# A change to a kernel

A Trainium2 kernel in Tile. Each change is traced through the code before it is run; then its result is given, and at the end why.

## The inputs

From the reference program:

~~~python
D_MODEL = 1024
BATCH = 1
SEQ = 256
DEPTH = 2
GRID_W = 64
CTX_LEN = 256
HEAD_DIM = 64
ROPE_BASE = 10000.0
RMS_EPS = 1e-6
GLA_HEADS = 4
GLA_DK = 32
GLA_DV = 64
GLA_LR = 16
GLA_NORMALIZER = 16.0
GLA_CHUNK = 64
DIFF_HEADS = 4
DIFF_HD = 64
DIFF_QB = 128
NA_HEADS = 4
NA_HD = 64
WIN_R = 8
WIN_C = 16
GLA_QK = GLA_HEADS * GLA_DK
GLA_V = GLA_HEADS * GLA_DV
DIFF_QK = DIFF_HEADS * 2 * DIFF_HD
DIFF_V = DIFF_HEADS * 2 * DIFF_HD
NA_W = NA_HEADS * NA_HD
MIX_WIDTH = GLA_V + DIFF_V + NA_W
IN_NAMES = ('gq', 'gk', 'gv', 'gg', 'gdf', 'gdb', 'dq', 'dk', 'dv', 'nq', 'nk', 'nv')
IN_SIZES = (GLA_QK, GLA_QK, GLA_V, GLA_V, GLA_LR, GLA_LR, DIFF_QK, DIFF_QK, DIFF_V, NA_W, NA_W, NA_W)
IN_COLS = sum(IN_SIZES)
FFN_DENSE = 2816
N_EXPERTS = 8
TOP_K = 2
FFN_EXPERT = 3584
N_DENSE = (DEPTH + 1) // 2
N_MOE = DEPTH // 2
kernel_name = 'hymba_gla_diff_natten_moe_prefix_dit'
_drawn_inputs = setup_inputs
def setup_inputs(seed: int = 0) -> dict:
    key = jax.random.key(seed)
    ks = jax.random.split(key, 24)
    f32 = jnp.float32
    nrm = lambda k, shape, s: jax.random.normal(k, shape, f32) * s
    D = D_MODEL
    return {
        'x': nrm(ks[0], (BATCH, SEQ, D), 1.0),
        'c': nrm(ks[1], (BATCH, D), 1.0),
        'ctx': nrm(ks[2], (BATCH, CTX_LEN, D), 1.0),
        'c_ctx': nrm(ks[3], (D,), 1.0),
        'w_mod': nrm(ks[4], (DEPTH, D, 6 * D), 0.5 * D ** -0.5),
        'b_mod': nrm(ks[5], (DEPTH, 6 * D), 0.01),
        'g_norm1': 1.0 + nrm(ks[6], (DEPTH, D), 0.1),
        'g_norm2': 1.0 + nrm(ks[7], (DEPTH, D), 0.1),
        'w_in': nrm(ks[8], (DEPTH, D, IN_COLS), D ** -0.5),
        'gla_w_dec_up': nrm(ks[9], (DEPTH, 2, GLA_LR, GLA_QK), GLA_LR ** -0.5),
        'gla_b_dec': nrm(ks[10], (DEPTH, 2, GLA_QK), 0.1),
        'gla_g_norm': 1.0 + nrm(ks[11], (DEPTH, GLA_DV), 0.1),
        'diff_lambda': nrm(ks[12], (DEPTH, 4, DIFF_HD), 0.1),
        'diff_g_norm': 1.0 + nrm(ks[13], (DEPTH, 2 * DIFF_HD), 0.1),
        'na_rpb': nrm(ks[14], (DEPTH, NA_HEADS, 2 * WIN_R - 1, 2 * WIN_C - 1), 0.1),
        'w_out': nrm(ks[15], (DEPTH, MIX_WIDTH, D), MIX_WIDTH ** -0.5),
        'w_ffn_gate': nrm(ks[16], (N_DENSE, D, FFN_DENSE), D ** -0.5),
        'w_ffn_up': nrm(ks[17], (N_DENSE, D, FFN_DENSE), D ** -0.5),
        'w_ffn_down': nrm(ks[18], (N_DENSE, FFN_DENSE, D), FFN_DENSE ** -0.5),
        'w_router': nrm(ks[19], (N_MOE, D, N_EXPERTS), D ** -0.5),
        'w_moe_gate': nrm(ks[20], (N_MOE, N_EXPERTS, D, FFN_EXPERT), D ** -0.5),
        'w_moe_up': nrm(ks[21], (N_MOE, N_EXPERTS, D, FFN_EXPERT), D ** -0.5),
        'w_moe_down': nrm(ks[22], (N_MOE, N_EXPERTS, FFN_EXPERT, D), FFN_EXPERT ** -0.5),
        'g_final': 1.0 + nrm(ks[23], (D,), 0.1),
    }
def setup_inputs(seed=0):
    import zlib
    import numpy as np
    out = dict(_drawn_inputs(seed))
    spreads = {}
    factors = {'b_mod': 3.014,
     'gla_b_dec': 6.884,
     'gla_g_norm': 3.104,
     'diff_lambda': 4.234,
     'na_rpb': 33.234}
    for name, (base, spread) in spreads.items():
        noise = np.random.default_rng([zlib.crc32(name.encode()), seed]).standard_normal(out[name].shape)
        drawn = base * np.exp(spread * noise) if base else spread * noise
        out[name] = __import__('jax').numpy.asarray(drawn.astype(out[name].dtype))
    for name, factor in factors.items():
        out[name] = (out[name] * factor).astype(out[name].dtype)
    return out
~~~

## The kernel

This version passes the check below. Parts that the changes do not touch are left out, as marked.

~~~python
import math
from contextlib import ExitStack
import numpy as np
import concourse.bass as bass
import concourse.tile as tile
from concourse import mybir
from concourse.bass import ds, ts
from concourse.masks import make_identity
from concourse._compat import with_exitstack
F32 = mybir.dt.float32
F32R = mybir.dt.float32r
U32 = mybir.dt.uint32
I32 = mybir.dt.int32
AF = mybir.ActivationFunctionType
ALU = mybir.AluOpType
AX = mybir.AxisListType
PSUM = bass.MemoryType.PSUM
P = 128
D = 1024
KD = 8
NL = 256
NT = 512
FD = 2816
FE = 3584
NE = 8
EPS = 1e-6
PRI = 1
FILLS = "21011010111002110010110011100|11|11100021101|00|2101101110212121110|2".split("|")
PF = (1, 3)
NBIG = 4
FB = 896
FK = FB // 128
CAPS = [P] * NBIG + [P // 2] * (NE - NBIG)
LN_EXP = "natural_log_exp_and_others"
C_GQ, C_GV, C_GD, C_DQ, C_DK, C_DV, C_NQ, C_NK, C_NV = 0, 256, 768, 800, 1312, 1824, 2336, 2592, 2848
TAB = {}
TAB_N = 0
# ... lines 38 to 41 left out
TAB_C = TAB["triu"][0]
TAB_D = TAB["scF"][0] - TAB_C
def host_consts():
    t = np.zeros((P, TAB_N), np.float32)
    def put(name, v):
        o, n = TAB[name]
        t[:, o:o + n] = np.asarray(v, np.float32).reshape(-1, n)
# ... lines 49 to 75 left out
    same = (p[:, None] // 64) == (p[None, :] // 64)
# ... lines 77 to 84 left out
):
    nc = tc.nc
    act = nc.scalar.activation
    tt = nc.vector.tensor_tensor
# ... lines 89 to 91 left out
    def f32(ap):
        return ap.bitcast(F32)
    const = ctx.enter_context(tc.tile_pool(name="const", bufs=1))
    ident = const.tile([P, P], F32, name="ident")
    make_identity(nc, ident)
    ones = const.tile([P, P], F32, name="ones")
    nc.vector.memset(ones, 1.0)
    eps_t = const.tile([P, 1], F32, name="eps_t")
    nc.vector.memset(eps_t, EPS)
    res = ctx.enter_context(tc.tile_pool(name="res", bufs=1))
    xT = res.tile([P, KD, NT], F32, name="xT")
    vT = const.tile([P, 2, P], F32, name="vT")
    modT = [const.tile([P, 48, 2], F32, name=f"modT{l}") for l in range(2)]
    Sz = const.tile([P, KD, 32], F32, name="Sz")
    nc.gpsimd.memset(Sz, 0.0)
    big = ExitStack()
    wk = big.enter_context(tc.tile_pool(name="wk", bufs=2))
    hp = big.enter_context(tc.tile_pool(name="hp", bufs=1))
    wp = big.enter_context(tc.tile_pool(name="wp", bufs=2))
    pmm = big.enter_context(tc.tile_pool(name="pmm", bufs=2, space=PSUM))
    ptp = big.enter_context(tc.tile_pool(name="ptp", bufs=2, space=PSUM))
    psc = big.enter_context(tc.tile_pool(name="psc", bufs=4, space=PSUM))
    def tmp(name):
        return wk.tile([P, 512], F32, tag="t", name=name, bufs=8)
    def bank(pool, name):
        return pool.tile([P, 512], F32, tag="b", name=name)
    def load_w(dram, kk, n):
        w32 = wp.tile([P, 2048], F32, tag="w32", name="w32", bufs=3)
        wh = wp.tile([P, 2048], F32R, tag="wh", name="wh", bufs=2)
        wl = wp.tile([P, 2048], F32R, tag="wl", name="wl", bufs=2)
        m = kk * n
        with tc.high_priority(offset=PRI):
            nc.sync.dma_start(w32[:, :m].rearrange("p (k n) -> p k n", n=n), dram)
            act(wh[:, :m], w32[:, :m], AF.Copy)
            tt(wl[:, :m], w32[:, :m], f32(wh[:, :m]), ALU.subtract)
        return (wh[:, :m].rearrange("p (k n) -> p k n", n=n),
                wl[:, :m].rearrange("p (k n) -> p k n", n=n))
    def mm3(ps, stat, mov, first, last):
        (sh, sl), (mh, ml) = stat, mov
        mm(ps, lhsT=sh, rhs=mh, start=first, stop=False)
        mm(ps, lhsT=sh, rhs=ml, start=False, stop=False)
        mm(ps, lhsT=sl, rhs=mh, start=False, stop=last)
# ... lines 134 to 149 left out
    sp = sps.enter_context(tc.tile_pool(name="sp", bufs=14))
    xld = []
    for t in range(4):
        xld.append(sp.tile([P, D], F32, tag="ld", name="xld"))
        nc.sync.dma_start(xld[t], (x if t < 2 else ctxt)[0, (t % 2) * P:(t % 2) * P + P, :])
    ssq0 = const.tile([P, 4], F32, name="ssq0")
    for t in range(4):
        jk = wp.tile([P, 1024], F32, tag="wmod", name="sqj", bufs=3)
# ... lines 158 to 176 left out
    sc_e = const.tile([P, 16], F32, name="sc_e")
# ... lines 178 to 182 left out
    def mod_finish(l, c0, ps, n):
        row = tmp("mrow")
        act(row[:, :n], ps[:, :n], AF.Copy)
        pt = bank(ptp, "ptmod")
        nq = n // P
        for q in range(nq):
            nc.tensor.transpose(pt[:, q * P:(q + 1) * P], row[:, q * P:(q + 1) * P], ident)
        mt = modT[l][:, c0 // P:c0 // P + nq, :]
        nc.vector.reduce_sum(mt, pt[:, :n].rearrange("p (q g s) -> p q s g", g=4, s=32)[:, :, 0:2, :], axis=AX.X)
        tt(mt, mt, bmT[l][:, c0 // P:c0 // P + nq].unsqueeze(2).to_broadcast([P, nq, 2]), ALU.add)
    def mod_cols(l, c0, n, pool=None):
        ps = bank(psc, "psmod")
        for k0 in (0, 4):
            if pool:
                w32 = pool.tile([P, D], F32, tag="ld", name="wmod0")
            else:
                w32 = wp.tile([P, 1024], F32, tag="wmod", name="wmod", bufs=3)
# ... lines 200 to 206 left out
    Amod = const.tile([P, 2, 2, KD, 2], F32, name="Amod")
    def make_A(l, n, ks=(0, 2, 4, 6)):
        g = (g1T if n == 0 else g2T)[l]
        o = 8 if n == 0 else 32
        for k in ks:
            a = Amod[:, l, n, k:k + 2]
            nc.vector.tensor_scalar_add(a, modT[l][:, o + k:o + k + 2, :], 1.0)
            tt(a, a, g[:, k:k + 2].unsqueeze(2).to_broadcast([P, 2, 2]), ALU.mult)
    def sumsq(acc, k, W):
        sq = tmp("sq")
        dst = acc[0] if k == 0 else sq
        act(dst[:, :W], xT[:, k, :W], AF.Square)
        if k == KD - 1:
            acc.append(sq)
        elif k:
            tt(acc[0][:, :W], acc[0][:, :W], sq[:, :W], ALU.add)
    def norm_rstd(acc, W):
        ps = bank(psc, "psn")
        for i in range(2):
            mm(ps[:, :W], lhsT=ones, rhs=acc[i][:, :W], start=i == 0, stop=i == 1)
        r = tmp("rstd")
        act(r[:, :W], ps[:, :W], AF.Ln, bias=eps_t, scale=1.0 / D)
        act(r[:, :W], r[:, :W], AF.Exp, scale=-0.5)
        return r
    def h_tiles():
        return (hp.tile([P, KD, NT], F32R, tag="hH", name="hH"),
                hp.tile([P, KD, NT], F32R, tag="hL", name="hL"))
    def norm_mod(l, n, r, W, h, ks=range(KD)):
        hH, hL = h
        o = 0 if n == 0 else 24
        for k in ks:
            t = tmp("nt")
            for s in range(W // NL):
                cs = slice(s * NL, s * NL + NL)
                sh = modT[l][:, o + k, s:s + 1]
                stt(t[:, cs], xT[:, k, cs], Amod[:, l, n, k, s:s + 1], r[:, cs], op0=ALU.mult, op1=ALU.mult)
                act(hH[:, k, cs], t[:, cs], AF.Identity, bias=sh)
                stt(hL[:, k, cs], t[:, cs], sh, f32(hH[:, k, cs]), op0=ALU.add, op1=ALU.subtract)
    def tb(name, src=None, base=0):
        o, n = TAB[name]
        return (src if src is not None else tab)[:, o - base:o - base + n]
    flip = [0]
    def copy_bal(dst, src, scale=None):
        flip[0] ^= 1
        if flip[0]:
            act(dst, src, AF.Copy, scale=1.0 if scale is None else scale)
        elif scale is None:
            nc.vector.tensor_copy(dst, src)
        else:
            nc.vector.tensor_scalar_mul(dst, src, scale)
    def win(l, c0, n):
        return w_in[l, :, c0:c0 + n].rearrange("(k p) n -> p k n", p=P)
    class FirstProj:
        def __init__(self, l, W):
            self.l, self.W = l, W
        def load(self):
            g32 = tmp("g32")[:, :256]
            g = wk.tile([P, 512], F32R, tag="t", name="gdw", bufs=8)
            nc.sync.dma_start(g32.rearrange("p (k n) -> p k n", n=32), win(self.l, C_GD, 32))
            gv = g.rearrange("p (k s n) -> p k s n", s=2, n=32)
            g3 = g32.rearrange("p (k n) -> p k n", n=32)
            act(gv[:, :, 0], g3, AF.Copy)
            tt(gv[:, :, 1], g3, f32(gv[:, :, 0]), ALU.subtract)
            self.ws = [g.rearrange("p (k n) -> p k n", n=64), load_w(win(self.l, C_GQ, 256), KD, 256)]
            self.ps = [bank(psc, "psp"), bank(pmm, "psp"), bank(pmm, "psp")]
        def load_v(self):
            self.wv = load_w(win(self.l, C_GV, 256), KD, 256)
        def run(self, h, ks):
            for k in ks:
                for j in range(2):
                    mm(self.ps[0][:64, :], lhsT=self.ws[0][:, k, :], rhs=h[j][:, k, :], start=k == 0 and j == 0, stop=k == KD - 1 and j == 1)
                for i, wc in ((1, self.W), (2, NT)):
                    m0, w = (i - 1) * P, self.ws[1]
                    mm3(self.ps[i][:, :wc], (w[0][:, k, m0:m0 + P], w[1][:, k, m0:m0 + P]),
                        (h[0][:, k, :wc], h[1][:, k, :wc]), k == 0, k == KD - 1)
        def out(self, dsts):
            for i, (d, n) in enumerate(zip(dsts, (64, P, P))):
                copy_bal(d[:n], self.ps[i][:n, :d.shape[1]])
# ... lines 285 to 303 left out
    def proj_tok(l, h, c0, ncols, tiles, dst, w0=None):
        hH, hL = h
        for b0 in range(0, ncols, 256):
            w = w0 or load_w(win(l, c0 + b0, 256), KD, 256)
            for t in tiles:
                ps = bank(pmm, "psq")
                for k in range(KD):
                    mm3(ps[:, :256], (hH[:, k, t * P:(t + 1) * P], hL[:, k, t * P:(t + 1) * P]),
                        (w[0][:, k, :], w[1][:, k, :]), k == 0, k == KD - 1)
                copy_bal(dst[:, t, b0:b0 + 256], ps[:, :256])
    def gla(l, h, fp, gqk, gv, gg, qdt, kit, stl, fill):
        full = l == 0
        QW = NT if full else NL
# ... lines 317 to 343 left out
        for d in range(2):
# ... lines 345 to 361 left out
            dec = wk.tile([P, 8], F32, tag="gdec", name="gdec")
# ... lines 363 to 384 left out
            S = None
            st = {}
            us = {}
            for tp in ((2, 0) if d == 0 else (2, 0)):
# ... lines 389 to 399 left out
                for n in order:
# ... lines 401 to 411 left out
                    S = Sn
# ... lines 413 to 416 left out
        for t in qt:
            parts = []
            for d in range(2):
# ... lines 420 to 424 left out
                am = (wk.tile([P, 512], F32, tag="att", name="gat", bufs=4) if d == 0 else tmp("gatb")).rearrange("p (h n) -> p h n", n=P)
# ... lines 426 to 432 left out
        for t in qt:
# ... lines 434 to 448 left out
            ss = wk.tile([P, 4], F32, tag="gss", name="gss")
# ... lines 450 to 458 left out
    def gla_mix(l, gg, mixH, mixL):
        for t in range(4 if l == 0 else 2):
            pt = bank(ptp, "pto")
            for j in range(2):
                nc.tensor.transpose(pt[:, j * P:(j + 1) * P], gg[:, t, j * P:(j + 1) * P], ident)
            pv = pt[:, :256].rearrange("p (j n) -> p j n", n=P)
            cs = slice(t * P, (t + 1) * P)
            act(mixH[:, 0:2, cs], pv, AF.Copy, scale=ggT[l])
            stt(mixL[:, 0:2, cs], pv, ggT[l], f32(mixH[:, 0:2, cs]), op0=ALU.mult, op1=ALU.subtract)
    def softmax_rows(ps, W, nsum, pe, col):
        mx = wk.tile([P, 1], F32, tag="mx", name="mx", bufs=6)
        nc.vector.tensor_reduce(mx, ps[:, :W], axis=AX.X, op=ALU.max, negate=True)
        act(pe[:, :W], ps[:, :W], AF.Exp, bias=mx, accum_out=nsum[:, col:col + 1])
    def transpose_keys(dst, qi, src, nk):
        pt = bank(ptp, "ptp")
        for kc in range(nk):
            nc.tensor.transpose(pt[:, kc * P:(kc + 1) * P], src[:, kc * P:(kc + 1) * P], ident)
        for j in range(0, nk, 2):
            copy_bal(dst[j // 2][:, :, qi * P:(qi + 1) * P],
                     pt[:, j * P:(j + 2) * P].rearrange("p (k n) -> p k n", n=P))
    def scores(name, q, k, W, q0, k0):
        ps = [bank(psc, name) for _ in range(2)]
        for m in range(2):
            r = slice(64 * m, 64 * m + 64)
            mm(ps[m][:, :W], lhsT=q[r, q0:q0 + P], rhs=k[r, k0:k0 + W], start=True, stop=True)
        return ps
    def rope(z, h0):
        pr = bank(psc, "psr")
        for j in range(2):
            mm(pr[:, j * NL:(j + 1) * NL], lhsT=tb("rot"), rhs=z[:, h0 + j, :NL], start=True, stop=True)
        t1 = tmp("rt1").rearrange("p (j n) -> p j n", n=NL)
        t2 = tmp("rt2").rearrange("p (j n) -> p j n", n=NL)
        tt(t1, z[:, h0:h0 + 2, :NL], tb("cos").unsqueeze(1).to_broadcast([P, 2, NL]), ALU.mult)
        tt(t2, pr.rearrange("p (j n) -> p j n", n=NL), tb("sin").unsqueeze(1).to_broadcast([P, 2, NL]), ALU.mult)
        tt(z[:, h0:h0 + 2, :NL], t1, t2, ALU.add)
    def diff(l, dq, dk, dv, heads, fill):
        for h in heads:
            for s in range(2 if l == 0 else 1):
                k0 = 0 if s == 0 else NL
                W = NT - k0
                nk = W // P
                aT = [wk.tile([P, 512], F32, tag="att", name="aT", bufs=4).rearrange("p (k n) -> p k n", n=NL)
                      for _ in range(nk // 2)]
                for qi in range(2):
                    pe = []
                    sm = wk.tile([P, 2], F32, tag="sm", name="sm", bufs=4)
# ... lines 505 to 527 left out
    def na_bias_load(l):
        nb = zp.tile([P, 2, 4, 4, 64], F32, tag="z5", name="nbias")
        base = rpb[l]
        for qi in range(2):
            for rr in range(2):
                for h in range(4):
                    src = bass.AP(base.tensor, base.offset + h * 465 + (4 + 2 * qi + rr) * 31 - 48,
                                  [[1, 64], [31, 4], [1, 64]])
                    nc.gpsimd.dma_start(nb[64 * rr:64 * rr + 64, qi, h], src)
        return nb
    def na_bias_mask(nb):
        nmask = tmp("nmask")
        nc.scalar.dma_start(nmask, k_tab[:, TAB["namask"][0]:TAB["namask"][0] + 512])
        bias = []
        for qi in range(2):
            bv = nb[:, qi].rearrange("p h r c -> p h (r c)")
            stt(bv, bv, 1.0, nmask[:, qi * NL:(qi + 1) * NL].unsqueeze(1).to_broadcast([P, 4, NL]),
                op0=ALU.mult, op1=ALU.add)
            bias.append(bv)
        return bias
    def na(l, nq, nk_, nv, bias, fill):
        began = False
        for s in range(2 if l == 0 else 1):
            k0 = 0 if s == 0 else NL
            W = NT - k0
            nk = W // P
            for hp_ in range(2):
                aTs = [[wk.tile([P, 512], F32, tag="att", name="nT", bufs=4).rearrange("p (k n) -> p k n", n=NL)
                        for _ in range(nk // 2)] for _ in range(2)]
                for qi in range(2):
                    ps2 = scores("psn_", nq[:, hp_], nk_[:, hp_], W, s * NL + qi * P, k0)
                    for hh in range(2):
# ... lines 560 to 562 left out
                        sm = wk.tile([P, 2], F32, tag="sm", name="smn", bufs=4)
# ... lines 564 to 579 left out
    def residual(ps, l, g0, m, W):
        for s in range(W // NL):
            cs = slice(s * NL, s * NL + NL)
            stt(xT[:, m, cs], ps[:, cs], modT[l][:, g0 + m, s:s + 1], xT[:, m, cs], op0=ALU.mult, op1=ALU.add)
    def mixer(l, h, fp, fill):
        nonlocal zp
        W = NT if l == 0 else NL
        zs = ExitStack()
        zr = ExitStack()
        zp = zs.enter_context(tc.tile_pool(name="zp", bufs=1, reuse_waits="tile"))
        zq = zr.enter_context(tc.tile_pool(name="zq", bufs=1, side="right", reuse_waits="tile"))
        gqk = zp.tile([P, W + NT], F32, tag="z0", name="gqk")
        gv = zp.tile([P, 4, 256], F32, tag="z1", name="gv")
        gg = zp.tile([P, W // P, 256], F32, tag="z2", name="gg")
        dq = zp.tile([P, 4, W], F32, tag="dq", name="dq")
        qdt = zp.tile([P, 2, W], F32, tag="z3", name="qdt")
        st0 = zp.tile([P, 7, 256], F32, tag="z5", name="st0")
        dk = zq.tile([P, 4, NT], F32, tag="dk", name="dk")
        dv = zq.tile([P, 4, NT], F32, tag="dv", name="dv")
        kit = zq.tile([P, 2, W], F32, tag="z4", name="kit")
        st1 = zq.tile([P, 7 if l == 0 else 6, 256], F32, tag="z6", name="st1")
# ... lines 601 to 617 left out
        nq = zp.tile([P, 2, W], F32, tag="z0", name="nq")
        nk_ = zp.tile([P, 2, NT], F32, tag="z3", name="nk")
        nv = zp.tile([P, 4, 256], F32, tag="z1", name="nv")
# ... lines 621 to 628 left out
        mH = hp.tile([P, KD, NT], F32R, tag="hH", name="mH")
        mL = hp.tile([P, KD, NT], F32R, tag="hL", name="mL")
        def split(ks):
            for k in ks:
                sv = dq[:, k - 2, :W] if k < 6 else nq[:, k - 6, :W]
                act(mH[:, k, :W], sv, AF.Copy)
                tt(mL[:, k, :W], sv, f32(mH[:, k, :W]), ALU.subtract)
# ... lines 636 to 656 left out
    def ffn(h, fill):
        hH, hL = h
        fs = ExitStack()
        fp = fs.enter_context(tc.tile_pool(name="fp", bufs=12))
        acc = None
        for f0, f1 in ((0, 12), (12, 22)):
            gs = []
            for fb in range(f0, f1, 2):
                wg = load_w(wf_g[0, :, fb * P:(fb + 2) * P].rearrange("(k p) n -> p k n", p=P), KD, 256)
                wu = load_w(wf_u[0, :, fb * P:(fb + 2) * P].rearrange("(k p) n -> p k n", p=P), KD, 256)
                for fi in range(2):
# ... lines 668 to 676 left out
                    gh = fp.tile([P, NT], F32R, tag="gh", name="gh")
                    gl = fp.tile([P, NT], F32R, tag="gl", name="gl")
# ... lines 679 to 696 left out
    def filler(todo, plan):
        plan = list(plan)
        def fill():
            for _ in range(int(plan.pop(0)) if plan else 0):
                if todo:
                    todo.pop(0)()
        return fill
    def pool(name, bufs=1, **kw):
        return ctx.enter_context(tc.tile_pool(name=name, bufs=bufs, reuse_waits="tile", **kw))
# ... lines 706 to 709 left out
    def open_ring():
        nonlocal mr32, wr, tab2
        mr32 = pool("mr32", 1, side="right")
        wr = mr32.tile([P, KD, 32], F32, name="wr")
        nc.gpsimd.memset(wr, 0.0)
        nc.gpsimd.dma_start(wr[:, :, 0:NE], w_router[0].rearrange("(k p) e -> p k e", p=P))
        tab2 = mr32.tile([P, TAB_D], F32, name="tab2")
        nc.gpsimd.dma_start(tab2, k_tab[:, TAB_C:TAB_C + TAB_D])
    def ring_tile(nm):
        return mr32.tile([P, 2048], F32, tag=nm, name="e32")
    def convert(i, w32, dram, kk, n, pl):
        wh = pl.tile([P, 2048], F32R, tag="wh", name="eh")
        wl = pl.tile([P, 2048], F32R, tag="wl", name="el")
# ... lines 723 to 730 left out
        st = 4 if i < 8 else (2 if i in (NE * 42 - 2, NE * 42 - 1) else 8)
        h3 = wh.rearrange("p (b n) -> p b n", n=256)
        l3 = wl.rearrange("p (b n) -> p b n", n=256)
        for a in range(0, 8, st):
            b = slice(a, a + st)
            act(h3[:, b], w[:, b], AF.Copy)
            tt(l3[:, b], w[:, b], f32(h3[:, b]), ALU.subtract)
        return wh, wl
    def prefetch(i):
        nonlocal mpr
        if i == 0:
            mpr = pool("mpr", 2, side="right")
        ready[i] = convert(i, ring_tile(f"r{i}"), wm_g[0, 0, i * 512:(i + 1) * 512, 0:512].rearrange("(k p) n -> p k n", p=P), 4, 512, mpr)
    zp = None
    pr = bank(psc, "psr")
# ... lines 746 to 751 left out
    def start_mods(k0):
        mod_cols(0, P * k0, 256, sp)
        mod_cols(0, D + P * k0, 256, sp)
# ... lines 755 to 766 left out
    lamc = const.tile([P, 2], F32, name="lamc")
# ... lines 768 to 770 left out
    lsum = const.tile([P, 4], F32, name="lsum")
# ... lines 772 to 777 left out
    gdl = const.tile([P, 2], F32, name="gdl")
# ... lines 779 to 781 left out
    tabp = big.enter_context(tc.tile_pool(name="tabp", bufs=1))
    tab = tabp.tile([P, TAB_C], F32, name="tab")
    nc.sync.dma_start(tab, k_tab[:, 0:TAB_C])
    mskF = tabp.tile([P, 2, P], U32, name="mskF")
    nc.sync.dma_start(mskF, k_mask)
    todo = [lambda j=j: mod_cols(0, 256 * j, 256) for j in range(8, 24)]
    todo += [lambda j=j: mod_cols(1, 256 * j, 256) for j in range(24)]
    acc = mixer(0, h, fp, filler(todo, FILLS[0]))
    make_A(0, 1)
# ... lines 791 to 796 left out
    acc = ffn(h, filler(todo, FILLS[2]))
    tc.keep_in_program_order(nc.scalar.preload_act_table_set(LN_EXP))
    make_A(1, 0)
    fill = filler(todo, FILLS[3])
# ... lines 801 to 820 left out
    mp = pool("mp")
    mpc = pool("mpc")
    mp2 = pool("mp2")
    mpw = pool("mpw")
    mp3 = pool("mp3")
    pgu = pool("pgu", 1, space=PSUM)
    pdn = pool("pdn", 1, space=PSUM)
    pmt = pool("pmt", 2, space=PSUM)
    slots = {"w": lambda: mpw.tile([P, 2048], F32, tag="w32", name="e32"),
             "c": lambda: mpc.tile([P, 2048], F32, tag="w32", name="e32"),
             "xh": lambda: mp.tile([P, 2048], F32, tag="xeH0", name="e32"),
             "xl": lambda: mp.tile([P, 2048], F32, tag="xeL0", name="e32"),
             "xt": lambda: mp2.tile([P, 2048], F32, tag="xtk", name="e32"),
             "y": lambda: mp2.tile([P, 2048], F32, tag="y", name="e32"),
             "xc": lambda: xT[:, :, NL:NT]}
    first = ["r0", "r1", "r2", "w", "c", "r0", "r1", "xh", "xl", "xt", "y", "r2", "xc"]
    ring = ["w", "c", "r0", "r1", "xh", "xl", "xt", "y", "r2", "xc"]
    until = {"xc": 36, "xt": 42, "y": 42, "xh": 62, "xl": 62}
    htH = mp.tile([P, 2, D], F32R, name="htH")
    htL = mp.tile([P, 2, D], F32R, name="htL")
    S = mp.tile([P, 2, NE, P], F32R, name="S")
    gates = mp.tile([P, 2, NE], F32, name="gates")
    posm = mp.tile([P, 2, NE], F32, name="posm")
    lg = mp.tile([P, 2, NE], F32, name="lg")
    sel = mp.tile([P, 2, NE], F32, name="sel")
    sc1 = mp.tile([P, 4], F32, name="sc1")
    cnt = mp.tile([P, NE], F32, name="cnt")
    posp = mp.tile([P, 2, NE], F32, name="posp")
    gatp = mp.tile([P, 2, NE], F32, name="gatp")
    perm = mp.tile([P, NE, NE], F32, name="perm")
    base = mp.tile([P, NE], F32, name="base")
    ordi = mp.tile([P, NE], I32, name="ordi")
    cnti = mp.tile([P, 1], I32, name="cnti")
    ssq = mp.tile([P, 2], F32, name="ssq")
    rank = mp2.tile([P, 2, NE, 2, NE], F32, name="rank")
    lgT = mp2.tile([P, NL], F32, name="lgT")
    plg = bank(pmt, "plg")
    for k in range(KD):
        g = 32 * (k % 4)
        mm(plg[g:g + 32, :NL], lhsT=wr[:, k, :], rhs=xT[:, k, NL:NT], start=k < 4, stop=k >= 4, skip_group_check=True)
    act(lgT, plg[:, :NL], AF.Copy)
    plt = bank(pmt, "plt")
    for t in range(2):
        nc.tensor.transpose(plt[:, t * P:(t + 1) * P], lgT[:, t * P:(t + 1) * P], ident)
    hts = []
    hpt = []
    for q in range(2):
        for t in range(2):
            if q == 0:
                hpt.append(pgu.tile([P, 2, 512], F32, tag="pg" if t == 0 else "pu", name="pht"))
            pt = hpt[t][:, q]
            for k in range(4):
                nc.tensor.transpose(pt[:, k * P:(k + 1) * P], xT[:, 4 * q + k, NL + t * P:NL + (t + 1) * P], ident)
            hts.append((t, slice(q * 512, (q + 1) * 512), pt))
    nc.vector.reduce_sum(lg, plt[:, 0:2 * P].rearrange("p (t g s) -> p t s g", g=4, s=32)[:, :, 0:NE, :], axis=AX.X)
    a0 = lg.unsqueeze(2).to_broadcast([P, 2, NE, NE])
# ... lines 877 to 883 left out
    def split_h(i0, n):
        for t, cs, pt in hts[i0:i0 + n]:
            tc.keep_in_program_order(act(htH[:, t, cs], pt, AF.Copy))
            tc.keep_in_program_order(tt(htL[:, t, cs], pt, f32(htH[:, t, cs]), ALU.subtract))
    split_h(0, 1)
    ppos = bank(pmt, "ppos")
    mm(ppos[:, 0:16], lhsT=tb("triu", tab2, TAB_C), rhs=sel.rearrange("p t e -> p (t e)"), start=True, stop=False,
       skip_group_check=True)
    mm(ppos[:, 8:16], lhsT=ones, rhs=sel[:, 0, :], start=False, stop=True, skip_group_check=True)
    stt(posm, ppos[:, 0:16].rearrange("p (t e) -> p t e", e=NE), 1.0, sel, op0=ALU.add, op1=ALU.mult)
    def onehots(e0, n, pos):
        return tt(S[:, :, e0:e0 + n, :], tb("iota", tab2, TAB_C).rearrange("p (a b n) -> p a b n", a=1, b=1).to_broadcast([P, 2, n, P]),
           pos[:, :, e0:e0 + n].unsqueeze(3).to_broadcast([P, 2, n, P]), ALU.is_equal)
    def onehots_twice():
        n = NE - NBIG
        it = tb("iota", tab2, TAB_C)[:, 0:P // 2].rearrange("p (a b n) -> p a b n", a=1, b=1).to_broadcast([P, n, 2, P // 2])
        for t in range(2):
            tt(S[:, t, NBIG:NE, :].rearrange("p e (d n) -> p e d n", d=2), it,
               posp[:, t, NBIG:NE].rearrange("p (e a b) -> p e a b", a=1, b=1).to_broadcast([P, n, 2, P // 2]), ALU.is_equal)
    tc.keep_in_program_order(onehots(0, 1, posm))
    split_h(1, 3)
    nc.vector.reduce_max(sc1[:, 0:2], lg, axis=AX.X)
# ... lines 906 to 911 left out
    xtk = mp2.tile([P, 2, D], F32, tag="xtk", name="xtk")
    ga2b, y32, gfb, ga2s = xT[:, 0:4, NL:NT], xT[:, 4:8, NL:NT], xT[:, 0:4, 0:NL], xT[:, 6:8, 0:NL]
    def part(ap, o):
        return ap[:, 2 * o:2 * o + 2]
    def half(ap):
        return ap.rearrange("p (a n) -> p a n", n=NL)
    def order_experts():
        pcnt = bank(pmt, "pcnt")
        for t in range(2):
            mm(pcnt[:, 0:NE], lhsT=ones, rhs=sel[:, t, :], start=t == 0, stop=t == 1)
        nc.vector.tensor_copy(cnt, pcnt[:, 0:NE])
        key = mp.tile([P, NE], F32, name="key")
        nc.vector.tensor_copy(key, cnt)
        nc.vector.memset(key[:, 0:1], 2.0 * NL)
        rk = mp.tile([P, NE, 2, NE], F32, name="rk")
# ... lines 927 to 931 left out
        rank1 = mp.tile([P, NE], F32, name="rank1")
# ... lines 933 to 936 left out
        for src, dst in ((posm, posp), (gates, gatp)):
            w = mp.tile([P, 2, NE, NE], F32, tag="pw", name="pw")
# ... lines 939 to 941 left out
    def order_index():
        i8 = tb("iota", tab2, TAB_C)[:, 0:NE]
        capr = tb("cap", tab2, TAB_C)
        w = mp.tile([P, 2, NE, NE], F32, tag="pw", name="pw")
        o = mp.tile([P, NE], F32, name="o")
# ... lines 947 to 952 left out
        over = mp.tile([P, NE], F32, name="over")
        tt(over, cnt, base, ALU.subtract)
        ov = mp.tile([P, 1], F32, name="ov")
# ... lines 956 to 959 left out
    def load_order():
        for p in range(1, NE):
            which[p] = nc.values_load(ordi[0:1, p:p + 1], engines=(mybir.EngineType.SP,), min_val=0, max_val=NE - 1)
    def add_x():
        for t in range(2):
            for q in range(2):
                pt = bank(pmt, "pxt")
                for k in range(4):
                    nc.tensor.transpose(pt[:, k * P:(k + 1) * P], xT[:, 4 * q + k, t * P:(t + 1) * P], ident)
                cs = slice(q * 512, (q + 1) * 512)
                tt(xtk[:, t, cs], xtk[:, t, cs], pt, ALU.add)
    def row_bc(dst, col):
        for q in range(2):
            pt = bank(pmt, "pbc")
            for k in range(4):
                mm(pt[:, k * P:(k + 1) * P], lhsT=col(4 * q + k).to_broadcast([P, P]), rhs=ident, start=True, stop=True)
            copy_bal(part(dst, q), half(pt))
    def slot32(i):
        if i < len(first):
            nm = first[i]
        else:
            nm = ring.pop(0)
            while i >= until.get(nm, i + 1):
                nm = ring.pop(0)
            ring.append(nm)
        return slots[nm]() if nm in slots else ring_tile(nm)
    def load_e(dram, kk, n):
        i = n_load[0]
        n_load[0] += 1
        wh, wl = ready[i] if i in ready else convert(i, slot32(i), dram, kk, n, (mpr, mpr, mpc)[i % 3])
        return wh.rearrange("p (k n) -> p k n", n=n), wl.rearrange("p (k n) -> p k n", n=n)
    def xe_tiles(g):
        return [mp.tile([P, KD, 256], F32R, tag=f"xe{c}{g}", name=f"xe{c}") for c in "HL"]
# ... lines 993 to 1006 left out
    def gather_small():
        n = (NE - NBIG) * (P // 2)
        xs = mp.tile([P, KD, n], F32, tag="xeH1", name="xs")
        for m in range(0, KD, 2):
            pt = bank(pmt, "pga")
            for mi in range(2):
                for i, (src, t) in enumerate(((htH, 0), (htL, 0), (htH, 1), (htL, 1))):
                    mm(pt[:, mi * n:(mi + 1) * n], lhsT=src[:, t, (m + mi) * P:(m + mi + 1) * P],
                       rhs=S[:, t, NBIG:NE, 0:P // 2], start=i == 0, stop=i == 3)
            copy_bal(xs[:, m:m + 2, :], pt.rearrange("p (m n) -> p m n", n=n))
        return xs
    def gate_up(w_ap, xe, j, ps):
        for half in range(2):
            w = load_e(w_ap[half * 512:(half + 1) * 512, j * 512:(j + 1) * 512].rearrange("(k p) n -> p k n", p=P), 4, 512)
            for k in range(4):
                mm3(ps, (xe[0][:, 4 * half + k, :], xe[1][:, 4 * half + k, :]), (w[0][:, k, :], w[1][:, k, :]),
                    half == 0 and k == 0, half == 1 and k == 3)
        return ps
    def act_mul(pg, pu):
        g = mp2.tile([P, 512], F32, tag="eg", name="eg", bufs=2)
        act(g, pg, AF.Silu)
        tt(g, g, pu, ALU.mult)
        return g
    def g_T(g):
        pt = bank(pmt, "pgt")
        for q in range(4):
            nc.tensor.transpose(pt[:, q * P:(q + 1) * P], g[:, q * P:(q + 1) * P], ident)
        gh = mp2.tile([P, 4, P], F32R, tag="gth", name="gth", bufs=2)
        gl = mp2.tile([P, 4, P], F32R, tag="gtl", name="gtl", bufs=2)
        pv = pt.rearrange("p (q n) -> p q n", n=P)
        act(gh, pv, AF.Copy)
        tt(gl, pv, f32(gh), ALU.subtract)
        return gh, gl
    NJ = FE // 512
    def down(w_ap, gt, j, pds):
        for half in range(2):
            w = load_e(w_ap[j * 512 + half * 256:j * 512 + (half + 1) * 256, :].rearrange("(k p) n -> p k n", p=P), 2, D)
            for k in range(2):
                q = 2 * half + k
                for (sh, mh, a, z) in ((0, 0, True, False), (0, 1, False, False), (1, 0, False, True)):
                    for o in range(2):
                        mm(pds[o], lhsT=gt[sh][:, q, :], rhs=w[mh][:, k, o * 512:(o + 1) * 512],
                           start=a and j == 0 and q == 0, stop=z and j == NJ - 1 and q == 3)
    def down_cols(w_ap, gt, pds, o):
        r0 = (NJ - 1) * 512
        w = load_e(w_ap[r0:r0 + 512, o * 512:(o + 1) * 512].rearrange("(k p) n -> p k n", p=P), 4, 512)
        for q in range(4):
            mm3(pds[o], (gt[0][:, q, :], gt[1][:, q, :]), (w[0][:, q, :], w[1][:, q, :]), False, q == 3)
    def scatter_pre(Sf, gate_col):
        pt = bank(pmt, "pst")
        for t in range(2):
            nc.tensor.transpose(pt[:, t * P:(t + 1) * P], f32(Sf(t)), ident)
        for t in range(2):
            mm(pt[:, 256:257], lhsT=f32(Sf(t)), rhs=gate_col(t), start=t == 0, stop=t == 1)
        ST = mp2.tile([P, 256], F32R, tag="ST", name="ST", bufs=2)
        nc.vector.tensor_copy(ST, pt[:, 0:256])
        gs = mp.tile([P, 1], F32, tag="gs", name="gs", bufs=2)
        nc.vector.tensor_copy(gs, pt[:, 256:257])
        return ST, gs, mp2.tile([P, 2, D], F32R, tag="y", name="yHL")
    def scatter_half(sc, pds, o, first=False):
        ST, gs, yHL = sc
        yo = part(y32, o)
        cs = slice(o * 512, (o + 1) * 512)
        yH, yL = yHL[:, 0, cs], yHL[:, 1, cs]
        stt(yo, half(pds[o]), gs, part(ga2b, o), op0=ALU.mult, op1=ALU.mult)
        act(half(yH), yo, AF.Copy)
        tt(half(yL), yo, half(f32(yH)), ALU.subtract)
        for t in range(2):
            py = bank(pmt, "py")
            mm(py, lhsT=ST[:, t * P:(t + 1) * P], rhs=yH, start=True, stop=False)
            mm(py, lhsT=ST[:, t * P:(t + 1) * P], rhs=yL, start=False, stop=True)
            if first:
                copy_bal(xtk[:, t, cs], py)
            else:
                tt(xtk[:, t, cs], xtk[:, t, cs], py, ALU.add)
    def expert(xe, wg, wu, wd, Sf, gate_col, tail, hooks=None, first=False, end=None):
        pds = None
        prev = None
        pgs, pus = [pgu.tile([P, 2, 512], F32, tag=tag, name=tag) for tag in ("pg", "pu")]
        for j in range(NJ):
            pg = gate_up(wg, xe, j, pgs[:, j % 2])
            if prev is not None:
                gt = g_T(prev)
            elif tail:
                tail[0]()
            pu = gate_up(wu, xe, j, pus[:, j % 2])
            g = act_mul(pg, pu)
            if prev is not None:
                if pds is None:
                    pds = [pdn.tile([P, 512], F32, tag=f"pd{o}", name="pd") for o in range(2)]
                down(wd, gt, j - 1, pds)
            elif tail:
                tail[1]()
            prev = g
            for f in (hooks or {}).get(j, ()):
                f()
        last = []
        def t0():
            last.append(g_T(prev))
        def t1():
            if end:
                tc.keep_in_program_order(nc.scalar.preload_act_table_set(LN_EXP))
                sc = scatter_pre(Sf, gate_col)
                new_xg()
                for o in range(2):
                    down_cols(wd, last[0], pds, o)
                    scatter_half(sc, pds, o)
                    end(o)
                return
            down(wd, last[0], NJ - 1, pds)
            sc = scatter_pre(Sf, gate_col)
            for o in range(2):
                scatter_half(sc, pds, o, first)
        return t0, t1
    def load_raw(dram, kk, n):
        i = n_load[0]
        n_load[0] += 1
        w32 = slot32(i)
        assert len(w32.shape) == 2
        wv = w32[:, :kk * n].rearrange("p (k n) -> p k n", n=n)
        nc.sync.dma_start(wv, dram)
        return wv
    def expert_small(xs, wg, wu, wd, e, tail, hooks, end=None):
        H = P // 2
        xv = xs[:, :, (e - NBIG) * H:(e - NBIG + 1) * H]
        pd = [None]
        HB = FB // 2
        NB = FE // FB
        def g_Ts(g):
            pt = bank(pmt, "pgt")
            for q in range(FK):
                nc.tensor.transpose(pt[:, q * H:(q + 1) * H], g[0:H, q * P:(q + 1) * P], ident[0:H, 0:H])
            gt = mp2.tile([P, FK, H], F32, tag="gts", name="gts")
            copy_bal(gt, pt[:, 0:FK * H].rearrange("p (q n) -> p q n", n=H))
            return gt
        def down_s(gt, j):
            if pd[0] is None:
                pd[0] = pdn.tile([P, 512], F32, tag=f"pd{e % 2}", name="pds")
            for q0 in range(0, FK, 2):
                kn = min(2, FK - q0)
                r0 = j * FB + q0 * P
                w = load_raw(wd[r0:r0 + kn * P, :].rearrange("(k p) n -> p k n", p=P), kn, D)
                for k in range(kn):
                    q = q0 + k
                    for o in range(2):
                        mm(pd[0][H * o:H * o + H, :], lhsT=gt[:, q, :], rhs=w[:, k, o * 512:(o + 1) * 512],
                           start=j == 0 and q == 0, stop=j == NB - 1 and q == FK - 1, skip_group_check=True)
        prev = None
        for j in range(NB):
            ps = pgu.tile([P, 2, 512], F32, tag=("pg", "pu")[j % 2], name="pgs")
            for c in range(KD // 2):
                ws = [load_raw(w_ap[c * 256:(c + 1) * 256, j * FB:(j + 1) * FB].rearrange("(k p) n -> p k n", p=P), 2, FB)
                      for w_ap in (wg, wu)]
                for k in range(2):
                    kk = 2 * c + k
                    for b in range(2):
                        for o in range(2):
                            mm(ps[H * o:H * o + H, b, 0:HB], lhsT=xv[:, kk, :], rhs=ws[o][:, k, b * HB:(b + 1) * HB],
                               start=kk == 0, stop=kk == KD - 1, skip_group_check=True)
                if c == 1:
                    if prev is not None:
                        gt = g_Ts(prev)
                    elif tail:
                        tail[0]()
            g = mp2.tile([P, FB], F32, tag="es", name="es")
            for b in range(2):
# ... lines 1173 to 1175 left out
            if prev is not None:
                down_s(gt, j - 1)
            elif tail:
                tail[1]()
            prev = g
            for f in (hooks or {}).get(j, ()):
                f()
        last = []
        def t0():
            last.append(g_Ts(prev))
        def t1():
            if end:
                tc.keep_in_program_order(nc.scalar.preload_act_table_set(LN_EXP))
                new_xg()
            down_s(last[0], NB - 1)
            pt = bank(pmt, "pst")
            for t in range(2):
                nc.tensor.transpose(pt[:, t * P:(t + 1) * P], f32(S[:, t, e, :]), ident)
            for t in range(2):
                mm(pt[:, 256:257], lhsT=f32(S[:, t, e, :]), rhs=gatp[:, t, e:e + 1], start=t == 0, stop=t == 1)
            ST = mp2.tile([P, 256], F32, tag="ST", name="STs", bufs=2)
            nc.vector.tensor_copy(ST, pt[:, 0:256])
            gs = mp.tile([P, 1], F32, tag="gs", name="gs", bufs=2)
            nc.vector.tensor_copy(gs, pt[:, 256:257])
            yo = part(y32, e % 2)
            stt(yo, half(pd[0]), gs, ga2s, op0=ALU.mult, op1=ALU.mult)
            for t in range(2):
                pys = []
                for o in range(2):
                    py = bank(pmt, "py")
                    mm(py, lhsT=ST[H * o:H * o + H, t * P:(t + 1) * P], rhs=yo[H * o:H * o + H], start=True, stop=True)
                    pys.append(py)
                for o in range(2):
                    cs = slice(o * 512, (o + 1) * 512)
                    tt(xtk[:, t, cs], xtk[:, t, cs], pys[o], ALU.add)
            if end:
                for o in range(2):
                    end(o)
        return t0, t1
    xg = None
    def new_xg():
        nonlocal xg
        xg = mp.tile([P, 2, D], F32, tag="xeH0", name="xg")
    ssq4 = mp.tile([P, 2, 2], F32, name="ssq4")
    junk = xT[:, 4:6, 0:NL]
    def square(o):
        for t in range(2):
            xo = half(xtk[:, t, o * 512:(o + 1) * 512])
            act(junk, xo, AF.Square, accum_out=ssq4[:, t, o:o + 1])
            tt(half(xg[:, t, o * 512:(o + 1) * 512]), xo, part(gfb, o), ALU.mult)
    def finish():
        tt(ssq, ssq4[:, :, 0], ssq4[:, :, 1], ALU.add)
        act(ssq, ssq, AF.Ln, bias=eps_t, scale=1.0 / D)
        act(ssq, ssq, AF.Exp, scale=-0.5)
        for t in range(2):
            for o in range(2):
                cs = slice(o * 512, (o + 1) * 512)
                xo = xg[:, t, cs]
                if o == 0:
                    act(xo, xo, AF.Copy, scale=ssq[:, t:t + 1])
                else:
                    nc.vector.tensor_scalar_mul(xo, xo, ssq[:, t:t + 1])
                (nc.scalar if o == 0 else nc.sync).dma_start(out[0, t * P:(t + 1) * P, cs], xo)
    def gather_at(e, n, xe, o=0):
        return gather(lambda t: S[:, t, e:e + n, :].rearrange("p e n -> p (e n)"), n * P, xe, o)
    xes = {}
    x01 = xe_tiles(1)
    gather_at(0, 1, x01)
    def gather_pair():
        xes[2] = gather_at(2, 2, xe_tiles(0))
    def gather_rest():
        xes[NBIG] = gather_small()
    def stack_ga2():
        for o in range(2):
            hs = slice(64 * o, 64 * o + 64)
            nc.vector.tensor_copy(ga2s[hs], part(ga2b, o)[hs])
    plan = {(0, 1): [order_experts], (0, 2): [order_index, lambda: onehots(1, 1, posp)], (0, 4): [lambda: gather_at(1, 1, x01, P), load_order],
            (0, 6): [lambda: row_bc(ga2b, lambda k: modT[1][:, 40 + k, 0:1])],
            (1, 1): [lambda: onehots(2, 2, posp)], (1, 4): [gather_pair],
            (2, 3): [add_x], (2, 5): [stack_ga2],
            (3, 1): [onehots_twice], (3, 4): [gather_rest],
            (4, 3): [lambda: row_bc(gfb, lambda k: gfT[:, k:k + 1])]}
    tail = None
    for e in range(NE):
        if e == 0:
            ws = [w[0, 0] for w in (wm_g, wm_u, wm_d)]
        else:
            ws = [w[0, ds(which[e], 1)].rearrange("o a b -> (o a) b") for w in (wm_g, wm_u, wm_d)]
        hooks = {j: f for (ee, j), f in plan.items() if ee == e}
        if e >= NBIG:
            tail = expert_small(xes[NBIG], *ws, e, tail, hooks, square if e == NE - 1 else None)
            continue
        xe, h = (x01, e * P) if e < 2 else (xes[2], (e - 2) * P)
        xv = (xe[0][:, :, h:h + P], xe[1][:, :, h:h + P])
        gt_ = gates if e == 0 else gatp
        tail = expert(xv, *ws, lambda t, e=e: S[:, t, e, :], lambda t, e=e, g=gt_: g[:, t, e:e + 1], tail, hooks, e == 0)
    tail[0]()
    tail[1]()
    finish()
    cv = nc.values_load(cnti[0:1, 0:1], min_val=0, max_val=NL)
    with tc.If(cv > 0):
        pc = mp3.tile([P, 2], F32, name="pc")
        gc = mp3.tile([P, 2], F32, name="gc")
        bc = mp3.tile([P, 1], F32, name="bc")
        S2 = mp3.tile([P, 2, P], F32R, name="S2")
        xe2 = xe_tiles(1)
        for blk in range(2):
            with tc.For_i(0, NE, 1) as ei:
# ... lines 1284 to 1287 left out
                for t in range(2):
                    ts_(S2[:, t, :], tb("iota", tab2, TAB_C), pc[:, t:t + 1], None, op0=ALU.is_equal)
                gather(lambda t: S2[:, t, :], P, xe2)
                xv = (xe2[0][:, :, 0:P], xe2[1][:, :, 0:P])
                sq_ = lambda w: w[0, ds(ei, 1)].rearrange("o a b -> (o a) b")
                for f in expert(xv, sq_(wm_g), sq_(wm_u), sq_(wm_d), lambda t: S2[:, t, :], lambda t: gc[:, t:t + 1], None):
                    f()
        new_xg()
        for o in range(2):
            square(o)
        finish()
_INS = ['x', 'c', 'ctx', 'c_ctx', 'w_mod', 'b_mod', 'g_norm1', 'g_norm2', 'w_in', 'gla_w_dec_up', 'gla_b_dec',
        'gla_g_norm', 'diff_lambda', 'diff_g_norm', 'na_rpb', 'w_out', 'w_ffn_gate', 'w_ffn_up', 'w_ffn_down',
        'w_router', 'w_moe_gate', 'w_moe_up', 'w_moe_down', 'g_final']
_OUTS = [((1, 256, 1024), 'float32')]
def kernel(**inputs):
# ... lines 1304 to 1312 left out
    for name, v in vals.items():
        a = _np.ascontiguousarray(v)
        arrays[f"in_{name}_dram"] = a
        args.append(nc.dram_tensor(f"in_{name}_dram", a.shape, _mybir.dt.from_np(a.dtype), kind="ExternalInput").ap())
    for i, (shape, dtype) in enumerate(_OUTS):
        dt = _mybir.dt.from_np(_np.dtype(dtype))
        args.append(nc.dram_tensor(f"out_{i}_dram", shape, dt, kind="ExternalOutput").ap())
# ... lines 1320 to 1325 left out
~~~

## The check

Each version is built for the chip and then run in the instruction-level simulator with its race detector on. The run must end, and the outputs must be finite and agree with the reference within bounds. A version can fail by a data race, a semaphore race, a deadlock, NaN or inf, wrong values, a read of memory that it has not written, or a refusal by the build. The simulator fills memory that was never written with NaN and refuses most reads of bytes that still belong to an earlier tile. Tile gives a tile its slot at its first write; tiles of one tag take their slots in the order in which the code first writes them, while other ready work may be reordered; a deadlock over slots is found when the kernel is built.

## Change 1, to the kernel above

~~~diff
--- before.py
+++ after.py
@@ -828,6 +828,11 @@
     pmt = pool("pmt", 2, space=PSUM)
     slots = {"w": lambda: mpw.tile([P, 2048], F32, tag="w32", name="e32"),
              "c": lambda: mpc.tile([P, 2048], F32, tag="w32", name="e32"),
+             "mh": lambda: mpr.tile([P, 2048], F32, tag="wh", name="e32"),
+             "ml": lambda: mpr.tile([P, 2048], F32, tag="wl", name="e32"),
+             "ch": lambda: mpc.tile([P, 2048], F32, tag="wh", name="e32"),
+             "cl": lambda: mpc.tile([P, 2048], F32, tag="wl", name="e32"),
+             "xm": lambda: mp.tile([P, 2048], F32, tag="xeL1", name="e32"),
              "xh": lambda: mp.tile([P, 2048], F32, tag="xeH0", name="e32"),
              "xl": lambda: mp.tile([P, 2048], F32, tag="xeL0", name="e32"),
              "xt": lambda: mp2.tile([P, 2048], F32, tag="xtk", name="e32"),
@@ -1153,6 +1158,8 @@
                            start=j == 0 and q == 0, stop=j == NB - 1 and q == FK - 1, skip_group_check=True)
         prev = None
         for j in range(NB):
+            if e == NBIG and j == 1:
+                ring.extend(["mh", "ml", "mh", "ml", "ch", "cl", "xm"])
             ps = pgu.tile([P, 2, 512], F32, tag=("pg", "pu")[j % 2], name="pgs")
             for c in range(KD // 2):
                 ws = [load_raw(w_ap[c * 256:(c + 1) * 256, j * FB:(j + 1) * FB].rearrange("(k p) n -> p k n", p=P), 2, FB)
@@ -1199,18 +1206,20 @@
             nc.vector.tensor_copy(gs, pt[:, 256:257])
             yo = part(y32, e % 2)
             stt(yo, half(pd[0]), gs, ga2s, op0=ALU.mult, op1=ALU.mult)
+            keep = tc.keep_in_program_order if end else lambda i: i
+            pys = {}
+            if end:
+                spare = [pgu.tile([P, 2, 512], F32, tag=tag, name="py") for tag in ("pg", "pu")]
             for t in range(2):
-                pys = []
                 for o in range(2):
-                    py = bank(pmt, "py")
+                    py = spare[o][:, t] if end else bank(pmt, "py")
                     mm(py, lhsT=ST[H * o:H * o + H, t * P:(t + 1) * P], rhs=yo[H * o:H * o + H], start=True, stop=True)
-                    pys.append(py)
+                    pys[t, o] = py
                 for o in range(2):
                     cs = slice(o * 512, (o + 1) * 512)
-                    tt(xtk[:, t, cs], xtk[:, t, cs], pys[o], ALU.add)
+                    keep(tt(xtk[:, t, cs], xtk[:, t, cs], pys[t, o], ALU.add))
             if end:
-                for o in range(2):
-                    end(o)
+                end()
         return t0, t1
     xg = None
     def new_xg():
@@ -1218,11 +1227,14 @@
         xg = mp.tile([P, 2, D], F32, tag="xeH0", name="xg")
     ssq4 = mp.tile([P, 2, 2], F32, name="ssq4")
     junk = xT[:, 4:6, 0:NL]
-    def square(o):
+    def squares():
         for t in range(2):
-            xo = half(xtk[:, t, o * 512:(o + 1) * 512])
-            act(junk, xo, AF.Square, accum_out=ssq4[:, t, o:o + 1])
-            tt(half(xg[:, t, o * 512:(o + 1) * 512]), xo, part(gfb, o), ALU.mult)
+            for o in range(2):
+                act(junk, half(xtk[:, t, o * 512:(o + 1) * 512]), AF.Square, accum_out=ssq4[:, t, o:o + 1])
+        for t in range(2):
+            for o in range(2):
+                cs = slice(o * 512, (o + 1) * 512)
+                tc.keep_in_program_order(tt(half(xg[:, t, cs]), half(xtk[:, t, cs]), part(gfb, o), ALU.mult))
     def finish():
         tt(ssq, ssq4[:, :, 0], ssq4[:, :, 1], ALU.add)
         act(ssq, ssq, AF.Ln, bias=eps_t, scale=1.0 / D)
@@ -1263,7 +1275,7 @@
             ws = [w[0, ds(which[e], 1)].rearrange("o a b -> (o a) b") for w in (wm_g, wm_u, wm_d)]
         hooks = {j: f for (ee, j), f in plan.items() if ee == e}
         if e >= NBIG:
-            tail = expert_small(xes[NBIG], *ws, e, tail, hooks, square if e == NE - 1 else None)
+            tail = expert_small(xes[NBIG], *ws, e, tail, hooks, squares if e == NE - 1 else None)
             continue
         xe, h = (x01, e * P) if e < 2 else (xes[2], (e - 2) * P)
         xv = (xe[0][:, :, h:h + P], xe[1][:, :, h:h + P])
@@ -1293,8 +1305,7 @@
                 for f in expert(xv, sq_(wm_g), sq_(wm_u), sq_(wm_d), lambda t: S2[:, t, :], lambda t: gc[:, t:t + 1], None):
                     f()
         new_xg()
-        for o in range(2):
-            square(o)
+        squares()
         finish()
 _INS = ['x', 'c', 'ctx', 'c_ctx', 'w_mod', 'b_mod', 'g_norm1', 'g_norm2', 'w_in', 'gla_w_dec_up', 'gla_b_dec',
         'gla_g_norm', 'diff_lambda', 'diff_g_norm', 'na_rpb', 'w_out', 'w_ffn_gate', 'w_ffn_up', 'w_ffn_down',
~~~

### Trace

1. The diff, hunk by hunk.
 - `slots` gains five names. `mh`/`ml` are F32 [P,2048] tiles in `mpr`, tags `wh`/`wl`. `ch`/`cl` are the same in `mpc`. `xm` is in `mp`, tag `xeL1`.
 - `expert_small`: at `e == NBIG and j == 1`, `ring` is extended by `mh, ml, mh, ml, ch, cl, xm`.
 - `t1` of `expert_small`: for the last expert, `py` comes from two `pgu` tiles (tags `pg`, `pu`), the adds are kept in program order, and `end()` takes no argument.
 - `square(o)` becomes `squares()`: four Squares into `ssq4`, then four multiplies into `xg`.
 - The main loop passes `squares`, and the block under `tc.If` calls `squares()`.

2. Sizes and dtypes. Tags `wh`/`wl` hold [P,2048] F32R, 8192 bytes per partition. The new tiles are also 8192 bytes. `xe_tiles` gives [P,8,256], again 8192 bytes. No tag grows. `load_raw` needs at most 2*1024 = 2048 or 2*896 = 1792 elements and asserts a 2-D tile, which all five satisfy.

3. Are `wh`/`wl` still needed by conversions in the main path once the ring is extended? Expert 3's tail runs during expert 4's j=0: `tail[0]()` at c=1 and `tail[1]()` after the activation. That tail holds the last `load_e`. At j=1 every later load is `load_raw`, so no later conversion of the main path writes those tags. `mpr` has 2 slots and `mh` appears twice, so two raw tiles rotate. `mpc` has 1 slot, and each reuse waits for matmuls that are earlier in program order. This closes for the main path.

4. Does `xm` overwrite `xeL1` while experts read it? `x01 = xe_tiles(1)` is read by experts 0 and 1 only. `xs` uses `xeH1`, not `xeL1`. By expert 4, j=1, `x01` has no later reader. The main path is sound here too.

5. PSUM in the last tail. `spare[o][:, t]` gives four separate banks, since a [P,2,512] tile covers two. For o=0 the operands sit on partitions 0-63, for o=1 on 64-127, and each pair of row tiles writes different banks. Each matmul is a single group with start and stop. The `pg` and `pu` tiles of j=2 and j=3 were read by the activation of their own j, before `t1`. `spare` then takes the slots after those reads. Nothing remains open.

6. `squares` reads `xtk` after the eight half adds. Each `ssq4[:, t, o:o+1]` is written once, and `finish` reads all four. `junk` is xT[:, 4:6, 0:NL], apart from `gfb` (k 0..3) and `ga2s` (k 6,7). `xg` is created by `new_xg()` before the multiplies in both callers. `expert` is never given an `end`, so its old `end(o)` form is not traced.

7. Who else pops the ring? Under `tc.If(cv > 0)` the loop body calls `expert(...)`, whose `gate_up` and `down` call `load_e`, which calls `convert(i, slot32(i), ...)`. The ring is a shared Python list and its new entries stay in it. Both paths are traced at build, whatever `cv` is.

8. Counting. A large expert loads 7*(2+2) + 7*2 = 42 times. Four of them make 168. A small expert loads 4*8 + 4*4 = 48 times, four make 192. The counter is therefore 360 when the If body is reached. All `until` limits (36, 42, 62) are long past, so `xc`, `xt`, `y`, `xh` and `xl` were dropped as they were popped. Left are `w, c, r0, r1, r2` and the seven new entries, 12 in all. None of the new names is in `until`, so none drops out. `xm` therefore comes once in every 12 loads.

9. What is live in tag `xeL1` there? `xe2 = xe_tiles(1)` is taken before the loop: tags `xeH1` and `xeL1` in `mp`, bufs=1. `gather(..., xe2)` fills it, and `xv` slices both parts. Every `gate_up` of j=0..6 reads `xe[1]`, which is the tile in `xeL1`. The loads in the body run: j=0 has 4, each of j=1..6 has 6 (gate 2, up 2, down 2), the tail has 2. The last gate/up load is number 37 counted from 0.

10. The first `xm` falls at one of loads 0..11, whichever entry stands first in the ring. Its first write is the DMA inside the conversion, and it needs the only slot of `xeL1`. That slot frees only after the last reader of `xe2[1]`, so not before the `mm3` at load 37. That matmul adds to weights from later loads and stands behind the TensorE matmuls that need the weights converted from `xm`. So DMA waits for release, release waits for matmuls, matmuls wait for conversion, and conversion waits for the DMA. The cycle closes inside one body.

11. A second instance of the same fault: `ch`/`cl` in `convert`. When `slot32(i)` returns `ch` and i % 3 == 2, `wh = pl.tile(tag="wh")` is in `mpc` with its single slot. The first write of `wh` is the `act` that reads the raw tile in that very slot. Twelve is a multiple of 3, so the residue of `ch` is fixed and this depends on the phase; adjacent `ch` and `cl` have different residues. It is only possible, and step 10 does not need it.

12. Could an unseen line reset the ring? Lines 1284 to 1287 stand in the loop body before S2 is built, and `pc`, `gc` and `bc` have to be computed there; parts of `convert` are also left out. The printed lines show no reset, and the passing code had no need for one: `w`, `c`, `r0`, `r1`, `r2` conflict with no tile of that body.

13. Weighing. The main path closes on every point. The block under the If keeps the enlarged ring, and `xm` asks for the single slot held by the live `xe2[1]`. This holds for every phase of the ring and needs no schedule luck, and a cycle over slots is found when the kernel is built. The expected result is a deadlock reported at build.

Verdict before the run: it deadlocks (chance of passing: 6 in 100).

### Result

The version deadlocked.

~~~text
DeadlockException: Deadlock detected!
Tile eh_13434 (needed by I-13437, InstActivation from kernel.py::736) is waiting for a slot of tag 'wh' of pool 'mpc' (bufs=1); all of that tag's slots are held by e32_13433.
If the tiles on a line above must be live at the same time, raise bufs= for their tag or give some of them another tag.
  line 1331, in kernel: with _tile.TileContext(nc) as tc:
~~~

## Trying a fix

Step 11 found it. Load 365, the If body's sixth, draws `ch` as e32_13433; 365 % 3 == 2 puts eh_13434 in the same single `mpc` `wh` slot, and I-13437 at line 736 must read one into the other. Dropping the borrowed names before `tc.If` also removes step 10's `xm` cycle.

~~~diff
--- before.py
+++ after.py
@@ -1286,4 +1286,5 @@
     finish()
     cv = nc.values_load(cnti[0:1, 0:1], min_val=0, max_val=NL)
+    ring[:] = [nm for nm in ring if nm in ("w", "c", "r0", "r1", "r2")]
     with tc.If(cv > 0):
         pc = mp3.tile([P, 2], F32, name="pc")
~~~

By load 360 every raw load of the small experts has drawn from all twelve entries, so the main path keeps the change. The filter leaves r0, r1, r2, w, c, none of which shares a tag with a conversion or with `xe2`. No tile or byte is added. The remaining risk is a fault that the build stop hid, such as the kept multiplies of `squares` under the If or the last tail's PSUM tiles; neither shows a cycle in the printed lines. Chance of passing: 88 in 100.

The patched version passed the check.

The build and run confirm that dropping the borrowed names before `tc.If` cures the deadlock; the patched version was not run on a chip. Filter entries were not tested singly, so the `xm` wait is unproven. Only the conditional block gives up the extra slots. "every raw load of the small experts has drawn from all twelve entries" is false: expert 4's first 8 loads, 166 to 173, precede `ring.extend`, and so do the two loads of expert 3's tail, 174 and 175.

## Why change 1 failed

The rule comes from the message and the code: a tile waits while all slots of its tag are held, and a source tile cannot be released before its own conversion has read it. Before the change, `w`, `c` and `r0` to `r2` were the entries left in the ring, and their tags clash neither with a converted tile nor with `xe2`. In the small experts the added names serve `load_raw`, which converts nothing.

On a chip. The build stops while the instructions are being ordered, so no program exists and nothing reaches a chip.

The trace in hindsight. The outcome was reached with another cause in first place: steps 9, 10 and 13 rest on `xm`, while the message names the pair of step 11.

Step 11 is false in "It is only possible": the phase follows from printed lines. After load 62 the ring cycles `w, c, r0, r1, r2`, with `w` at 63. At load 176, the first after the extension, it stands at `r1, r2, w, c, r0`, so `ch` falls on load 185 and every twelfth after it, 365 included. It comes before `xm`, which is load 367. Step 6 is false in "the eight half adds": two `t` by two `o` give four.

Step 8's counts, 168, 192 and 360, hold on recount, as does load 37 in step 9. The `xm` wait looks sound but was not shown by a run; the patched version lacks it, since the filter drops `xm` too. Step 12's doubt about a hidden reset is settled by the message, which shows a borrowed tile serving a conversion. Steps 10 and 11 leaned on a partly left-out `convert`.

To carry over. When a staging ring gains slots that are also the destination tags of a conversion, follow the ring into every later user, conditional blocks included. Compute its phase against the pool choice, and check that no source tile takes the single slot its own converted tile needs.
